# A change to a kernel

A Trainium2 kernel in Tile. Each change is traced through the code before it is run; then its result is given, and at the end why.

## The inputs

From the reference program:

~~~python
D_MODEL = 1024
BATCH = 1
SEQ = 1024
DEPTH = 1
GRID_W = 64
CTX_LEN = 256
F_GROUPS = 4
F_GROUP_DIM = 128
F_WIDTH = F_GROUPS * F_GROUP_DIM
DN_HEADS = 8
DN_HEAD_DIM = 128
DN_WIDTH = DN_HEADS * DN_HEAD_DIM
CONV_K = 3
CHUNK = 64
N_DIR = 2
IN_SPLITS = (F_WIDTH, F_WIDTH, 3 * DN_WIDTH, DN_WIDTH, N_DIR * DN_HEADS, N_DIR * DN_HEADS, D_MODEL, D_MODEL)
IN_COLS = sum(IN_SPLITS)
IN_OFFSETS = tuple(int(o) for o in np.cumsum(IN_SPLITS)[:-1])
DEEPNORM_ALPHA = (2 * DEPTH) ** 0.25
DEEPNORM_BETA = (8 * DEPTH) ** -0.25
EPS = 1e-6
kernel_name = 'hybrid_fourier_deltanet_dit'
_drawn_inputs = setup_inputs
def setup_inputs(seed: int = 0) -> dict:
    key = jax.random.key(seed)
    ks = jax.random.split(key, 17)
    f32 = jnp.float32
    def nrm(k, shape, scale):
        return jax.random.normal(k, shape, f32) * scale
    x = nrm(ks[0], (BATCH, SEQ, D_MODEL), 1.0)
    c = nrm(ks[1], (BATCH, D_MODEL), 1.0)
    ctx = nrm(ks[2], (BATCH, CTX_LEN, D_MODEL), 1.0)
    c_ctx = nrm(ks[3], (D_MODEL,), 1.0)
    w_mod = nrm(ks[4], (DEPTH, D_MODEL, 3 * D_MODEL), 0.5 * D_MODEL ** -0.5)
    b_mod = nrm(ks[5], (DEPTH, 3 * D_MODEL), 0.02)
    w_in = nrm(ks[6], (DEPTH, D_MODEL, IN_COLS), D_MODEL ** -0.5)
    conv_w = nrm(ks[7], (DEPTH, CONV_K, 3 * DN_WIDTH), CONV_K ** -0.5)
    a_log = jnp.log(jax.random.uniform(ks[8], (DEPTH, N_DIR, DN_HEADS), f32, 1.0, 16.0))
    dt = jnp.exp(jax.random.uniform(ks[9], (DEPTH, N_DIR, DN_HEADS), f32, math.log(1e-3), math.log(1e-1)))
    dt_bias = dt + jnp.log(-jnp.expm1(-dt))
    dn_norm_w = 1.0 + nrm(ks[10], (DEPTH, DN_HEAD_DIM), 0.02)
    w_dn_out = nrm(ks[11], (DEPTH, DN_WIDTH, D_MODEL), DEEPNORM_BETA * DN_WIDTH ** -0.5)
    w_fmix = nrm(ks[12], (DEPTH, F_GROUPS, F_GROUP_DIM, F_GROUP_DIM), F_GROUP_DIM ** -0.5)
    w_f_out = nrm(ks[13], (DEPTH, F_WIDTH, D_MODEL), DEEPNORM_BETA * F_WIDTH ** -0.5)
    w_out = nrm(ks[14], (DEPTH, D_MODEL, D_MODEL), DEEPNORM_BETA * D_MODEL ** -0.5)
    ln_g = 1.0 + nrm(ks[15], (DEPTH, D_MODEL), 0.02)
    ln_b = nrm(ks[16], (DEPTH, D_MODEL), 0.02)
    return {'x': x, 'c': c, 'ctx': ctx, 'c_ctx': c_ctx, 'w_mod': w_mod, 'b_mod': b_mod,
            'w_in': w_in, 'conv_w': conv_w, 'a_log': a_log, 'dt_bias': dt_bias,
            'dn_norm_w': dn_norm_w, 'w_dn_out': w_dn_out, 'w_fmix': w_fmix, 'w_f_out': w_f_out,
            'w_out': w_out, 'ln_g': ln_g, 'ln_b': ln_b}
def setup_inputs(seed=0):
    import zlib
    import numpy as np
    out = dict(_drawn_inputs(seed))
    spreads = {}
    factors = {'ctx': 8.0,
     'c_ctx': 8.0,
     'b_mod': 8.0,
     'a_log': 8.0,
     'dt_bias': 6.395,
     'dn_norm_w': 180.849,
     'ln_g': 22.608,
     'ln_b': 23.165,
     'w_fmix': 4.782,
     'w_f_out': 4.876}
    for name, (base, spread) in spreads.items():
        noise = np.random.default_rng([zlib.crc32(name.encode()), seed]).standard_normal(out[name].shape)
        drawn = base * np.exp(spread * noise) if base else spread * noise
        out[name] = jnp.asarray(drawn.astype(out[name].dtype))
    for name, factor in factors.items():
        out[name] = (out[name] * factor).astype(out[name].dtype)
    return out
~~~

## The kernel

This version passes the check below. Parts that the changes do not touch are left out, as marked.

~~~python
import itertools
from contextlib import ExitStack
import numpy as np
import concourse.bass as bass
import concourse.tile as tile
from concourse import mybir
F32 = mybir.dt.float32
F32R = mybir.dt.float32r
BF16 = mybir.dt.bfloat16
I32 = mybir.dt.int32
AF = mybir.ActivationFunctionType
ALU = mybir.AluOpType
PSUM = bass.MemoryType.PSUM
DRAM = bass.MemoryType.DRAM
P = 128
D = 1024
NT = 1024
NX = 256
KT = D // P
HEADS = 8
NCH = NT // P
NXC = NX // P
NU = NCH + NXC
GROUPS = (range(0, 4), range(4, 8), range(8, NU))
RATE = 1.5
GA, GB, EY, GATE1 = 0.3, 0.0021, 0.6, True
TAKE = (2, 2, 2, 2, 2, 1, 1, 4)
EPS = 1e-6
ALPHA = 2.0 ** 0.25
NEG = -1e30
QSCALE = 128.0 ** -0.5
BLK_FVAL, BLK_FGATE, BLK_Q, BLK_K, BLK_V, BLK_DG, BLK_RF, BLK_RD, BLK_BD = 0, 4, 8, 16, 24, 32, 40, 48, 56
class Net:
    def __init__(self, tc, es, a, out, dbg=None):
        self.tc, self.es, self.a, self.out = tc, es, a, out
        self.nc = tc.nc
        self.dbg = dbg or {}
    def pool(self, name, bufs=1, es=None, **kw):
        return (es or self.es).enter_context(self.tc.tile_pool(name=name, bufs=bufs, **kw))
    def dump(self, name, ap, idx=None):
        if name in self.dbg:
            dst = self.dbg[name]
            if idx is not None:
                dst = dst[idx]
            if ap.dtype == F32R:
                ap = ap.bitcast(F32)
            self.nc.sync.dma_start(out=dst, in_=ap)
    def rsqrt(self, pool, x, shape, tag):
        v = self.nc.vector
        y = pool.tile(shape, F32, tag=tag + "y", name=tag + "y")
        t = pool.tile(shape, F32, tag=tag + "t", name=tag + "t")
# ... lines 52 to 59 left out
        return y
    def split(self, x, hi, lo, eng=None):
        self.nc.scalar.copy(out=hi, in_=x)
        (eng or self.nc.gpsimd).tensor_tensor(out=lo, in0=x, in1=hi.bitcast(F32), op=ALU.subtract)
    def turns(self):
        self.turn = not self.turn
        return self.nc.vector if self.turn else self.nc.gpsimd
    def mm3(self, ps, lh, ll, rh, rl, first, last):
        mm = self.nc.tensor.matmul
        mm(ps, lhsT=lh, rhs=rh, start=first, stop=False)
        mm(ps, lhsT=lh, rhs=rl, start=False, stop=False)
        mm(ps, lhsT=ll, rhs=rh, start=False, stop=last)
    def constants(self):
        nc, a = self.nc, self.a
        c = self.cpool
        def parts(tile, spec):
            at, r = 0, []
            for n, pat, kw in spec:
                ap = tile[:, at:at + n]
                at += n
                r.append(ap.rearrange(pat, **kw) if pat else ap)
            return r
        di = ("p (d i) -> p d i", dict(d=2))
        self.cst = c.tile([P, a["cst"].shape[1]], F32, name="cst")
# ... lines 84 to 86 left out
        self.cst0 = self.start.tile([P, a["cst0"].shape[1]], F32, name="cst0")
# ... lines 88 to 91 left out
        self.ident_b = c.tile([P, P], BF16, name="ident_b")
        nc.vector.tensor_copy(out=self.ident_b, in_=self.ident)
        self.mask = c.tile([P, 2, P], BF16, name="mask")
        nc.vector.tensor_copy(out=self.mask, in_=mask)
        self.sel = c.tile([64, 16], F32R, name="sel")
        for r in (0, 32):
            nc.vector.tensor_copy(out=self.sel[r:r + 32], in_=self.ident[r:r + 32, r:r + 16])
    def psums(self):
        self.ps_main = self.pool("ps_main", 2, space=PSUM)
        self.ps_s = self.pool("ps_s", 4, space=PSUM)
    def main(self):
        return self.ps_main.tile([P, NT], F32, tag="main", name="main")
    def s(self):
        return self.ps_s.tile([P, 512], F32, tag="s", name="s")
    def weight(self, src, k=KT):
        raw = self.wp.tile([P, KT, P], F32, tag="wraw", name="wraw")
        hi = self.wp.tile([P, KT, P], F32R, tag="whi", name="whi")
        lo = self.wp.tile([P, KT, P], F32R, tag="wlo", name="wlo")
        self.nc.sync.dma_start(out=raw[:, :k], in_=src)
        self.split(raw[:, :k], hi[:, :k], lo[:, :k], self.turns() if self.both else None)
        return hi, lo
    def latent(self, src, rhs, k, done):
        def job(w):
            hi, lo = w
            rh, rl = rhs
            ps = self.main()
            for kt in range(k):
                for half in range(2):
                    s = slice(512 * half, 512 * half + 512)
                    self.mm3(ps[:, s], hi[:, kt], lo[:, kt], rh[:, kt, s], rl[:, kt, s], kt == 0, kt == k - 1)
                yield 1.3
            done(ps)
        return src, k, job
    def win(self, blk, done):
        return self.latent(self.a["win"][blk], (self.hh, self.hl), KT, done)
    def winx(self, blk, done):
        def job(w):
            hi, lo = w
            ps = self.s()[:, :NX]
            for kt in range(KT):
                self.mm3(ps, hi[:, kt], lo[:, kt], self.xh[:, kt], self.xl[:, kt], kt == 0, kt == KT - 1)
            yield 2.6
            done(ps)
        return self.a["win"][blk], KT, job
    def plain(self, f):
        def job(w):
            f()
            yield 0.0
        return None, 0, job
# ... lines 141 to 143 left out
        def fetch(i):
            for j in range(i, len(jobs)):
                if jobs[j][0] is not None:
                    if j not in ahead:
                        ahead[j] = self.weight(jobs[j][0], jobs[j][1])
                    return
# ... lines 150 to 155 left out
    def weave(self, lead, fill, rate):
        owed = 0.0
        for t in lead:
            owed += t * rate
            while owed > 0:
                q = next(fill, None)
                if q is None:
                    owed = float("-inf")
                    break
                owed -= q
    def pe_add(self, x, n, erow, ec):
        nc = self.nc
        ps = self.s()
        for r in range(2):
            nc.tensor.matmul(ps[64 * r:64 * r + 64], lhsT=self.ident[0:16, 2 * n + r:2 * n + r + 1].to_broadcast([16, 64]),
                             rhs=erow, start=True, stop=True)
        nc.vector.tensor_tensor(out=x[:, 0:512], in0=ps, in1=x[:, 0:512], op=ALU.add)
        nc.gpsimd.tensor_tensor(out=x[:, 512:], in0=x[:, 512:], in1=ec, op=ALU.add)
    def codes(self, pool):
        er = pool.tile([16, 512], F32, name="er")
        ec = pool.tile([P, 512], F32, name="ec")
        self.nc.scalar.dma_start(out=er, in_=self.a["er"])
        self.nc.scalar.dma_start(out=ec, in_=self.a["ec"])
        return er, ec
    def head(self, first):
        nc, a = self.nc, self.a
        v, act, gp = nc.vector, nc.scalar, nc.gpsimd
        hp = self.hpool
        self.hh = hp.tile([P, KT, NT], F32R, tag="hh", name="hh")
        self.hl = hp.tile([P, KT, NT], F32R, tag="hl", name="hl")
        self.xh = self.start.tile([P, KT, NX], F32R, name="xh")
        self.xl = self.start.tile([P, KT, NX], F32R, name="xl")
        with ExitStack() as es:
            sp = self.pool("ln", 1, es)
            t = sp.tile([P, KT, 2], F32, name="silt")
            cs = sp.tile([P, KT, 2], F32, name="cs")
# ... lines 192 to 195 left out
            xT = sp.tile([P, KT, NT + NX], F32, name="xT")
            def tiles(k, src):
                x = sp.tile([P, D], F32, tag="x", name=f"x{k}", bufs=8)
                nc.sync.dma_start(out=x, in_=src)
                return x
            def normalise(xs):
                m = len(xs)
                st = sp.tile([P, m, 2, 6], F32, tag=f"st{m}", name="st", bufs=2)
                mv = sp.tile([P, m, 2], F32, tag=f"mv{m}", name="mv", bufs=2)
# ... lines 205 to 208 left out
                ve = sp.tile([P, m], F32, tag=f"ve{m}", name="ve", bufs=2)
                v.tensor_scalar(out=ve, in0=mv[:, :, 1], scalar1=EPS, scalar2=None, op0=ALU.add)
                rs = self.rsqrt(sp, ve, [P, m], f"lnr{m}")
                nb = sp.tile([P, m], F32, tag=f"nb{m}", name="nb", bufs=2)
# ... lines 213 to 219 left out
            def transposed(xs, off):
                m = len(xs) * P
                for kt in range(KT):
                    ps = self.s()[:, :m]
                    for i, x in enumerate(xs):
                        nc.tensor.transpose(out=ps[:, i * P:(i + 1) * P], in_=x[:, kt * P:(kt + 1) * P],
                                            identity=self.ident)
                    act.copy(out=xT[:, kt, off:off + m], in_=ps)
# ... lines 228 to 230 left out
            for g in range(4):
                if g == 1:
                    ws = [self.weight(a["win"][b]) for b in first]
                for k2 in range(KT):
                    w = sp.tile([P, 512], F32, tag="wmod", name="wmod", bufs=5)
                    nc.sync.dma_start(out=w, in_=a["wm"][g][:, k2])
                    wm.append(w)
            mod = sp.tile([P, 4, 2, 2, 2], F32, name="mod")
            def modulation(g):
# ... lines 240 to 242 left out
                row = sp.tile([2, 512], F32, tag="mrow", name="mrow")
# ... lines 244 to 252 left out
            def modulate(g):
                m = mod[:, g]
                for kt in (2 * g, 2 * g + 1):
                    for s, cols, hi, lo in ((0, slice(0, NT), self.hh, self.hl), (1, slice(NT, NT + NX), self.xh, self.xl)):
                        x = xT[:, kt, cols]
                        v.tensor_scalar(out=x, in0=x, scalar1=m[:, kt % 2, 1, s:s + 1], scalar2=m[:, kt % 2, 0, s:s + 1],
                                        op0=ALU.mult, op1=ALU.add)
                        self.split(x, hi[:, kt], lo[:, kt], self.turns())
            def begin(g):
                for kt in (2 * g, 2 * g + 1):
                    for ps, (wh, wl) in zip(out, ws):
                        for half in range(2):
                            c = slice(512 * half, 512 * half + 512)
                            self.mm3(ps[:, c], wh[:, kt], wl[:, kt], self.hh[:, kt, c], self.hl[:, kt, c],
                                     kt == 0, kt == KT - 1)
# ... lines 268 to 292 left out
    def tables(self, bd, sp):
        nc = self.nc
        v, act, gp = nc.vector, nc.scalar, nc.gpsimd
        NC = NCH + NXC
# ... lines 297 to 304 left out
        t = lambda nm: sp.tile(sh, F32, name=nm)
        keep = lambda nm: g.tile(sh, F32, name=nm)
# ... lines 307 to 324 left out
        ea = sp.tile([P, 16], F32, name="ea")
# ... lines 326 to 329 left out
        G, Gl = t("G"), t("Gl")
# ... lines 331 to 342 left out
        self.grow = g.tile([64, NC * P], F32R, name="grow")
        nc.vector.memset(self.grow.bitcast(F32), 0.0)
        for c0 in range(0, NC, 4):
# ... lines 346 to 354 left out
    def conv(self, pool, ps, blk, dst, n, view=lambda x: x, bufs=4):
        v, act = self.nc.vector, self.nc.scalar
        w = lambda i: self.cw[:, blk:blk + 1, i]
        x = pool.tile([P, n], F32, tag="tmp", name="cv", bufs=bufs)
        act.mul(out=x, in_=ps, mul=w(1))
        v.scalar_tensor_tensor(out=x[:, 1:], in0=ps[:, :n - 1], scalar=w(0), in1=x[:, 1:], op0=ALU.mult, op1=ALU.add)
        v.scalar_tensor_tensor(out=x[:, :n - 1], in0=ps[:, 1:], scalar=w(2), in1=x[:, :n - 1], op0=ALU.mult, op1=ALU.add)
        t = pool.tile([P, n], F32, tag="tmp", name="th", bufs=bufs)
        act.activation(out=t, in_=x, func=AF.Tanh, scale=0.5)
        v.scalar_tensor_tensor(out=dst, in0=view(t), scalar=1.0, in1=view(x), op0=ALU.add, op1=ALU.mult)
    def silu2(self, pool, ps, tag, bufs):
        v, act = self.nc.vector, self.nc.scalar
        t = pool.tile([P, NT], F32, tag=tag, name="silu2", bufs=bufs)
        act.activation(out=t, in_=ps, func=AF.Tanh, scale=0.5)
        v.scalar_tensor_tensor(out=t, in0=t, scalar=1.0, in1=ps, op0=ALU.add, op1=ALU.mult)
        return t
    def context_jobs(self, pool):
        jobs = []
        for h in range(HEADS):
            for i, blk in enumerate((BLK_K, BLK_V)):
                def done(ps, h=h, i=i, blk=blk):
                    o = pool.tile([P, NX], F32, tag="cx", name="cx", bufs=2)
                    self.conv(pool, ps, blk + h - BLK_Q, o, NX, bufs=3)
                    self.nc.scalar.dma_start(out=self.kvx[h][:, i], in_=o)
                jobs.append(self.winx(blk + h, done))
        return jobs
    def tok(self, src, units):
        ps = self.s()
        for i, u in enumerate(units):
            self.nc.tensor.transpose(out=ps[:, i * P:(i + 1) * P], in_=src(u), identity=self.ident)
        return ps
    def norms(self, ps, units, ss):
        for i, u in enumerate(units):
            junk = self.dn.tile([P, P], F32, tag="junk", name="junk")
            self.nc.scalar.activation(out=junk, in_=ps[:, i * P:(i + 1) * P], func=AF.Square, accum_out=ss[:, u:u + 1])
    def qkv_jobs(self, h, G):
        nc, dn = self.nc, self.dn
        v, act, gp = nc.vector, nc.scalar, nc.gpsimd
        ch = lambda x: x.rearrange("p (c i) -> p c i", i=P)
        def begin():
            G.kq = dn.tile([P, NCH, 2, P], F32, tag="kq", name="kq", bufs=2)
            G.x = dn.tile([P, 2, NX], F32, tag="kvx", name="kvx", bufs=2)
            nc.scalar.dma_start(out=G.x, in_=self.kvx[h])
            G.k = lambda u: G.kq[:, u, 0] if u < NCH else G.x[:, 0, (u - NCH) * P:(u - NCH + 1) * P]
            G.q = lambda u: G.kq[:, u, 1]
            G.ss = dn.tile([P, 2, NU], F32, tag="ss", name="ss", bufs=2)
            G.vt = dn.tile([P, NU, P], F32, tag="vt", name="vt", bufs=2)
            G.small = lambda nm, shape: dn.tile(shape, F32, tag=nm, name=nm, bufs=2)
        def k_done(ps):
            begin()
            self.conv(dn, ps, 8 + h, G.kq[:, :, 0], NT, ch)
            G.ktok = dn.tile([P, NU, P], F32, tag="ktok", name="ktok")
            for us in GROUPS:
                pk = self.tok(G.k, us)
                self.norms(pk, us, G.ss[:, 0])
                n = len(us)
                v.tensor_copy(out=G.ktok[:, us[0]:us[0] + n], in_=pk[:, :n * P].rearrange("p (u e) -> p u e", u=n))
        def q_done(ps):
# ... lines 413 to 428 left out
        def v_done(ps):
            vT = dn.tile([P, NT], F32, tag="tmp", name="vT", bufs=4)
            self.conv(dn, ps, 16 + h, vT, NT)
            src = lambda u: vT[:, u * P:(u + 1) * P] if u < NCH else G.x[:, 1, (u - NCH) * P:(u - NCH + 1) * P]
            for us in GROUPS:
                pv = self.tok(src, us)
                for i, u in enumerate(us):
                    act.mul(out=G.vt[:, u], in_=pv[:, i * P:(i + 1) * P], mul=G.sv[:, u:u + 1])
        return [self.win(BLK_K + h, k_done), self.win(BLK_Q + h, q_done), self.win(BLK_V + h, v_done)]
    def deltanet(self, h, G, side):
        nc, dn = self.nc, self.dn
        v, act, gp = nc.vector, nc.scalar, nc.gpsimd
        col = lambda t, d, u: t[:, 8 * d + h, u:u + 1]
        zp = G.zp = dn.tile([P, 2, NU + NCH, P], F32, tag="zp", name="zp")
        for u0 in range(0, NU, 2):
            us = range(u0, u0 + 2)
            W = 2 if u0 < NCH else 1
            E = []
            for d in range(2):
                e = dn.tile([P, 2, P], F32, tag="E", name="E", bufs=4)
                ps = self.s()[:, :2 * P]
                nc.tensor.matmul(ps, lhsT=self.sel[:, 8 * d + h:8 * d + h + 1].to_broadcast([64, P]),
                                 rhs=self.grow[:, u0 * P:(u0 + 2) * P], start=True, stop=False)
                nc.tensor.matmul(ps, lhsT=self.ident_b, rhs=self.mask[:, d].unsqueeze(1).to_broadcast([P, 2, P]),
                                 start=False, stop=True)
                for i, u in enumerate(us):
                    act.activation(out=e[:, i], in_=ps[:, i * P:(i + 1) * P], func=AF.Exp, bias=col(self.nG, d, u))
                E.append(e)
            ps2 = self.s()
            for i, u in enumerate(us):
                ps = ps2[:, i * W * P:(i + 1) * W * P]
                nc.tensor.matmul(ps, lhsT=G.k(u), rhs=G.kq[:, u].rearrange("p a i -> p (a i)") if W == 2 else G.k(u),
                                 start=True, stop=True)
                for d in range(2):
                    o = zp[:, d, u:u + NU + 1:NU] if W == 2 else zp[:, d, u:u + 1]
                    v.scalar_tensor_tensor(out=o, in0=ps.rearrange("p (a i) -> p a i", a=W), scalar=G.c[:, d, u:u + 1],
                                           in1=E[d][:, i].unsqueeze(1).to_broadcast([P, W, P]), op0=ALU.mult, op1=ALU.mult)
            yield EY
        G.kdec = dn.tile([P, 2, NU, P], F32, tag="kdec", name="kdec")
        yield from self.inverse(G, side)
        for d in range(2):
            gp.tensor_tensor(out=G.kdec[:, d], in0=G.ktok, in1=G.ce[:, d].unsqueeze(2).to_broadcast([P, NU, P]), op=ALU.mult)
        yield from self.scan(h, G)
    def inverse(self, G, side):
        nc, dn = self.nc, self.dn
        v, act, gp = nc.vector, nc.scalar, nc.gpsimd
        mm = nc.tensor.matmul
        zp = G.zp
        Q = [slice(32 * b, 32 * b + 32) for b in range(4)]
        H = [slice(0, 64), slice(64, 128)]
        blk = lambda d, r, c: zp[r, d, :NU, c]
        C = self.C
        for b in range(4):
            act.copy(out=C[Q[b], 0:NU], in_=blk(0, Q[b], Q[b]))
            v.transpose(out=C[Q[b], NU:2 * NU], in_=blk(1, Q[b], Q[b]))
        X = dn.tile([P, 32, 32], F32, tag="X", name="X")
        turned = C.rearrange("p u c -> p c u")
        v.transpose(out=X, in_=turned)
        yield 2.5
        for l in range(30, 0, -1):
            w = 31 - l
            B = dn.tile([P, 240], F32, tag="B", name="B")[:, :w * l].rearrange("p (c r) -> p c r", r=l)
            v.tensor_tensor(out=B, in0=X[:, l + 1:, l:l + 1].to_broadcast([P, w, l]),
                            in1=X[:, l:l + 1, :l].to_broadcast([P, w, l]), op=ALU.mult)
            v.tensor_tensor(out=X[:, l + 1:, :l], in0=X[:, l + 1:, :l], in1=B, op=ALU.subtract)
            next(side, None)
            yield GA + GB * w * l
        v.memset(X.rearrange("p c r -> p (c r)")[:, ::33], -1.0)
        v.transpose(out=turned, in_=X)
        Ct = dn.tile([P, 2 * NU, 32], F32, tag="Ct", name="Ct")
        flat = lambda x: x.rearrange("p u i -> p (u i)")
        v.transpose(out=flat(Ct), in_=flat(C[:, :2 * NU]))
        V = lambda d, r, u: C[r, u] if d == 0 else Ct[r, NU + u]
        Vt = lambda d, r, u: Ct[r, u] if d == 0 else C[r, NU + u]
        for b in range(4):
            act.copy(out=blk(0, Q[b], Q[b]), in_=C[Q[b], 0:NU])
            act.copy(out=blk(1, Q[b], Q[b]), in_=Ct[Q[b], NU:])
        yield 4.0
        y1, y2 = self.s()[:, :32 * NU], self.s()[:, :32 * NU]
        Y = dn.tile([P, 32, 32], F32, tag="X", name="Y")[:, :NU]
        pairs = ((0, 0, 1), (0, 2, 3), (1, 1, 0), (1, 3, 2))
        for u in range(NU):
            for d, i, j in pairs:
                mm(y1[Q[j], 32 * u:32 * u + 32], lhsT=zp[Q[i], d, u, Q[j]], rhs=Vt(d, Q[i], u), start=True, stop=True)
        act.copy(out=Y, in_=y1.rearrange("p (u i) -> p u i", u=NU))
        yield 0.6
        for u in range(NU):
            for d, i, j in pairs:
                mm(y2[Q[i], 32 * u:32 * u + 32], lhsT=Y[Q[j], u], rhs=V(d, Q[j], u), start=True, stop=True)
        y2v = y2.rearrange("p (u i) -> p u i", u=NU)
        for d, i, j in pairs:
            act.copy(out=blk(d, Q[i], Q[j]), in_=y2v[Q[i]])
        T = self.T64
        gp.tensor_copy(out=T[Q[0], :, 0:32], in_=Ct[Q[0], 0:NU])
        gp.tensor_copy(out=T[Q[1], :, 32:64], in_=Ct[Q[1], 0:NU])
        gp.tensor_copy(out=T[Q[2], :, 0:32], in_=C[Q[2], NU:2 * NU])
        gp.tensor_copy(out=T[Q[3], :, 32:64], in_=C[Q[3], NU:2 * NU])
        v.transpose(out=T[Q[1], :, 0:32], in_=blk(0, Q[0], Q[1]))
        v.transpose(out=T[Q[2], :, 32:64], in_=blk(1, Q[3], Q[2]))
        yield 2.0
        pairs = ((0, 0, 1), (1, 1, 0))
        for us in (range(0, 8), range(8, NU)):
            n, u0 = len(us), us[0]
            y1, y2 = self.s()[:, :64 * n], self.s()[:, :64 * n]
            Y = dn.tile([P, 32, 32], F32, tag="X", name="Y")[:, :16].rearrange("p (u a) i -> p u (a i)", a=2)[:, :n]
            for u in us:
                for d, i, j in pairs:
                    o = 64 * (u - u0)
                    mm(y1[H[j], o:o + 64], lhsT=zp[H[i], d, u, H[j]], rhs=T[H[i], u], start=True, stop=True)
            act.copy(out=Y, in_=y1.rearrange("p (u i) -> p u i", u=n))
            yield 0.6
            for u in us:
                for d, i, j in pairs:
                    o = 64 * (u - u0)
                    mm(y2[H[i], o:o + 64], lhsT=Y[H[j], u - u0], rhs=zp[H[j], d, u, H[j]], start=True, stop=True)
            y2v = y2.rearrange("p (u i) -> p u i", u=n)
            for d, i, j in pairs:
                act.copy(out=zp[H[i], d, u0:u0 + n, H[j]], in_=y2v[H[i]])
            yield 0.6
    def scan(self, h, G):
        nc, dn = self.nc, self.dn
        v, act = nc.vector, nc.scalar
        mm = nc.tensor.matmul
        zp = G.zp
        col = lambda t, d, u: t[:, 8 * d + h, u:u + 1]
        acc = G.acc = dn.tile([P, NCH, P], F32, tag="acc", name="acc")
        S = [dn.tile([P, P], F32, tag=f"S{d}", name=f"S{d}") for d in range(2)]
        seen = set()
        for t in range(NU):
            us = [(NCH + t, NU - 1 - t) if t < NXC else (t - NXC, NU - 1 - t)][0]
            new, last = t == 0, t == NU - 1
            R = {}
            for d, u in enumerate(us):
                if new:
                    R[d] = G.vt[:, u]
                    continue
                ps = self.s()[:, :P]
                mm(ps, lhsT=G.k(u), rhs=S[d], start=True, stop=True)
                R[d] = dn.tile([P, P], F32, tag="R", name="R", bufs=4)
                v.scalar_tensor_tensor(out=R[d], in0=ps, scalar=col(self.eG, d, u), in1=G.vt[:, u],
                                       op0=ALU.mult, op1=ALU.subtract)
            yield 0.4
            qs = {}
            if t >= NXC:
                qs2 = self.s()
                for d, u in enumerate(us):
                    qs[d] = qs2[:, d * P:(d + 1) * P]
                    mm(qs[d], lhsT=G.q(u), rhs=S[d], start=True, stop=True)
            y = {}
            for d, u in enumerate(us):
                ps = self.s()[:, :P]
                mm(ps, lhsT=zp[:, d, u], rhs=R[d], start=True, stop=True)
                y[d] = zp[:, d, u]
                act.mul(out=y[d], in_=ps, mul=-1.0) if new else act.copy(out=y[d], in_=ps)
            for d, u in enumerate(us):
                if d not in qs:
                    continue
                if u not in seen:
                    act.mul(out=acc[:, u], in_=qs[d], mul=col(self.eG, d, u))
                else:
                    v.scalar_tensor_tensor(out=acc[:, u], in0=qs[d], scalar=col(self.eG, d, u), in1=acc[:, u],
                                           op0=ALU.mult, op1=ALU.add)
            yield 0.4
            if not last:
                for d, u in enumerate(us):
                    ps = self.s()[:, :P]
                    mm(ps, lhsT=G.kdec[:, d, u], rhs=y[d], start=True, stop=True)
                    if new:
                        v.tensor_copy(out=S[d], in_=ps)
                    else:
                        v.scalar_tensor_tensor(out=S[d], in0=S[d], scalar=col(self.egl, d, u), in1=ps,
                                               op0=ALU.mult, op1=ALU.add)
            for d, u in enumerate(us):
                if t < NXC:
                    continue
                if u in seen:
                    ps = self.s()[:, :P]
                    for e in range(2):
                        mm(ps, lhsT=zp[:, e, NU + u], rhs=zp[:, e, u], start=e == 0, stop=e == 1)
                    v.tensor_tensor(out=acc[:, u], in0=ps, in1=acc[:, u], op=ALU.add)
                seen.add(u)
            yield 0.4
        self.dump("oraw", acc, h)
    def finish(self, h, G):
        nc, dn, acc = self.nc, self.dn, G.acc
        v, act = nc.vector, nc.scalar
        so, s2 = G.small("so", [P, NCH]), G.small("s2", [P, NCH])
        for u in range(NCH):
            junk = dn.tile([P, P], F32, tag="junk", name="junk")
            act.activation(out=junk, in_=acc[:, u], func=AF.Square, accum_out=so[:, u:u + 1])
            if u % 2:
                yield
        v.tensor_tensor(out=s2, in0=G.sq, in1=G.sq, op=ALU.mult)
        v.scalar_tensor_tensor(out=so, in0=so, scalar=1.0 / P, in1=s2, op0=ALU.mult, op1=ALU.mult)
        v.tensor_scalar(out=so, in0=so, scalar1=EPS, scalar2=None, op0=ALU.add)
        yield
        f = self.rsqrt(dn, so, [P, NCH], "orms")
        v.scalar_tensor_tensor(out=f, in0=G.sq, scalar=0.5, in1=f, op0=ALU.mult, op1=ALU.mult)
        yield
        for u in range(NCH):
            act.mul(out=acc[:, u], in_=acc[:, u], mul=f[:, u:u + 1])
            if u % 2:
                yield
        og = G.gate
        for us in GROUPS[:2]:
            ps = self.tok(lambda u: acc[:, u], us)
            s = slice(us[0] * P, us[0] * P + 512)
            v.scalar_tensor_tensor(out=og[:, s], in0=ps, scalar=self.nw, in1=og[:, s], op0=ALU.mult, op1=ALU.mult)
            yield
        nc.sync.dma_start(out=self.og[h], in_=og)
        self.dump("og", og, h)
    def fourier_jobs(self, sp):
        nc, a = self.nc, self.a
        v, act, gp = nc.vector, nc.scalar, nc.gpsimd
        tab = sp.tile([P, 4, 2, 257], F32, name="tab")
        nc.scalar.dma_start(out=tab, in_=a["ftab"])
        row = sp.tile([1, 257], F32, name="frow")
        nc.scalar.dma_start(out=row, in_=a["frow"])
        wf = sp.tile([P, 4, P], F32, tag="fxe", name="wfm")
        nc.scalar.dma_start(out=wf, in_=a["wfm"])
        cwg = sp.tile([P, 4, 2, P], F32, name="cwg")
        fh = sp.tile([P, 4, NT], F32R, name="fh")
        fl = sp.tile([P, 4, NT], F32R, name="fl")
        gates = {}
        def mixers():
            for g in range(4):
                for t in range(2):
                    ps = self.s()[:, :P]
                    nc.tensor.matmul(ps, lhsT=self.dft[:, t], rhs=wf[:, g], start=True, stop=True)
                    v.tensor_copy(out=cwg[:, g, t], in_=ps)
        def mix(g, ps):
            u = sp.tile([P, NT], F32, tag="fu", name="fu", bufs=2)
            act.copy(out=u, in_=ps)
            xe = sp.tile([P, 513], F32, tag="fxe", name="fxe")
            xo = sp.tile([P, 512], F32, tag="fxo", name="fxo")
            gp.tensor_copy(out=xe[:, 0:1], in_=u[:, 0:1])
            gp.tensor_copy(out=xe[:, 512:513], in_=u[:, 512:513])
            gp.memset(xo[:, 0:1], 0.0)
            v.tensor_tensor(out=xe[:, 1:512], in0=u[:, 1:512], in1=u[:, 1023:512:-1], op=ALU.add)
            v.tensor_tensor(out=xo[:, 1:512], in0=u[:, 1:512], in1=u[:, 1023:512:-1], op=ALU.subtract)
            f = sp.tile([P, 4, 257], F32, tag="ff", name="ff")
            v.tensor_tensor(out=f[:, 0, 0:256], in0=xe[:, 0:256], in1=xe[:, 512:256:-1], op=ALU.add)
            gp.tensor_copy(out=f[:, 0, 256:257], in_=xe[:, 256:257])
            gp.tensor_tensor(out=f[:, 1, 0:256], in0=xe[:, 0:256], in1=xe[:, 512:256:-1], op=ALU.subtract)
            gp.tensor_copy(out=f[:, 2, 0:1], in_=xo[:, 0:1])
            v.tensor_tensor(out=f[:, 2, 1:256], in0=xo[:, 1:256], in1=xo[:, 511:256:-1], op=ALU.subtract)
            v.tensor_tensor(out=f[:, 3, 0:255], in0=xo[:, 1:256], in1=xo[:, 511:256:-1], op=ALU.add)
            gp.tensor_copy(out=f[:, 3, 255:256], in_=xo[:, 256:257])
            ab = sp.tile([P, 4, 2, P], F32, tag="fab", name="fab")
            for s in range(4):
                ps = self.s()[:, :2 * P]
                for j in range(2):
                    nc.tensor.matmul(ps[:, j * P:(j + 1) * P], lhsT=f[:, s, j * P:(j + 1) * P],
                                     rhs=cwg[:, g, s // 2], start=True, stop=True)
                act.copy(out=ab[:, s], in_=ps.rearrange("p (j e) -> p j e", j=2))
            arow = sp.tile([1, P], F32, tag="arow", name="arow")
            ps = self.s()[:, :P]
            nc.tensor.matmul(ps[0:1], lhsT=f[:, 0, 256:257], rhs=cwg[:, g, 0], start=True, stop=True)
            v.tensor_copy(out=arow, in_=ps[0:1])
            y = sp.tile([P, NT], F32, tag="fy", name="fy")
            for par in range(2):
                n = 256 if par else 257
                pp, pq = self.s()[:, :n], self.s()[:, :256]
                for j in range(2):
                    nc.tensor.matmul(pp, lhsT=ab[:, par, j], rhs=tab[:, par, j, :n], start=j == 0, stop=par == 1 and j == 1)
                if not par:
                    nc.tensor.matmul(pp, lhsT=arow, rhs=row, start=False, stop=True)
                for j in range(2):
                    nc.tensor.matmul(pq, lhsT=ab[:, 2 + par, j], rhs=tab[:, 2 + par, j, :256], start=j == 0, stop=j == 1)
                qs = sp.tile([P, 256], F32, tag="fq", name="fq")
                act.copy(out=qs, in_=pq)
                if par:
                    v.tensor_tensor(out=y[:, 1:512:2], in0=pp, in1=qs, op=ALU.subtract)
                    v.tensor_tensor(out=y[:, 1023:512:-2], in0=pp, in1=qs, op=ALU.add)
                else:
                    v.tensor_tensor(out=y[:, 0:512:2], in0=pp[:, :256], in1=qs, op=ALU.subtract)
                    v.tensor_copy(out=y[:, 512:513], in_=pp[:, 256:257])
                    v.tensor_tensor(out=y[:, 1022:512:-2], in0=pp[:, 1:256], in1=qs[:, 1:], op=ALU.add)
            gp.tensor_tensor(out=y, in0=y, in1=gates.pop(g), op=ALU.mult)
            self.dump("fy", y, g)
            self.split(y, fh[:, g], fl[:, g])
        def gate(g, ps):
            gates[g] = self.silu2(sp, ps, "fg", 2)
        def out(nb, ps):
            t = sp.tile([P, NT], F32, tag="fg", name="yf", bufs=2)
            act.copy(out=t, in_=ps)
            nc.scalar.dma_start(out=self.yf[nb], in_=t)
        jobs = [self.plain(mixers)]
        for g in range(4):
            if g:
                jobs.append(self.win(BLK_FGATE + g, lambda ps, g=g: gate(g, ps)))
            jobs.append(self.win(BLK_FVAL + g, lambda ps, g=g: mix(g, ps)))
        outs = [self.latent(a["wfo"][nb], (fh, fl), 4, lambda ps, nb=nb: out(nb, ps)) for nb in range(KT)]
        return jobs, outs, gate
    def gate_job(self, h, G):
        def done(ps):
            G.gate = self.silu2(self.dn, ps, "gate", 1)
        return self.win(BLK_DG + h, done)
    def merge_jobs(self, n):
        v, act = self.nc.vector, self.nc.scalar
        def rf(ps):
            t = self.dn.tile([P, NT], F32, tag="tmp", name="rf", bufs=4)
            y = self.dn.tile([P, NT], F32, tag="tmp", name="rfy", bufs=4)
            self.nc.sync.dma_start(out=y, in_=self.yf[n])
            act.activation(out=t, in_=ps, func=AF.Tanh, scale=0.5)
            v.scalar_tensor_tensor(out=y, in0=t, scalar=1.0, in1=y, op0=ALU.add, op1=ALU.mult)
            self.nc.sync.dma_start(out=self.af[n], in_=y)
        def rd(ps):
            t = self.dn.tile([P, NT], F32, tag="tmp", name="rd", bufs=4)
            act.activation(out=t, in_=ps, func=AF.Tanh, scale=0.5)
            self.nc.sync.dma_start(out=self.td[n], in_=t)
        return [self.win(BLK_RF + n, rf), self.win(BLK_RD + n, rd)]
    def gate_rows(self, sp):
        nc, a = self.nc, self.a
        v, act = nc.vector, nc.scalar
        t = sp.tile([P, KT], F32, name="gt")
        acc = sp.tile([P, D], F32, tag="fg", name="gacc", bufs=2)
        g = sp.tile([P, D], F32, tag="fg", name="gx", bufs=2)
        ones = sp.tile([P, P], F32, name="ones")
# ... lines 748 to 751 left out
        brow = sp.tile([1, D], F32, tag="fy", name="brow")
        nc.scalar.dma_start(out=brow, in_=a["bg"])
        for kt in range(KT):
            w = self.wp.tile([P, D], F32, tag="wraw", name="wgate")
# ... lines 756 to 766 left out
    def heads_out(self):
        a = self.a
        oh = self.oh = self.hpool.tile([P, KT, NT], F32R, tag="hh", name="oh")
        ol = self.ol = self.hpool.tile([P, KT, NT], F32R, tag="hl", name="ol")
        self.wd = [self.weight(a["wdo"][nb]) for nb in range(2)]
        self.pd = [self.main() for _ in range(2)]
        for i in range(HEADS - 1):
            self.split(self._load(self.wp, "wraw", self.og[i], 2), oh[:, i], ol[:, i], self.turns())
            for nb in range(2):
                self.out_step(nb, i)
                yield 1.3
    def out_step(self, nb, kt):
        hi, lo = self.wd[nb]
        for half in range(2):
            s = slice(512 * half, 512 * half + 512)
            self.mm3(self.pd[nb][:, s], hi[:, kt], lo[:, kt], self.oh[:, kt, s], self.ol[:, kt, s], kt == 0, kt == KT - 1)
    def tail(self):
        nc, a = self.nc, self.a
        v, act, gp = nc.vector, nc.scalar, nc.gpsimd
        self.both = True
        with ExitStack() as es:
            sp = self.pool("z", 1, es)
            zh = [sp.tile([P, NT], F32R, name=f"zh{k}") for k in range(KT)]
            zl = [sp.tile([P, NT], F32R, name=f"zl{k}") for k in range(KT)]
            i = HEADS - 1
            self.split(self._load(self.wp, "wraw", self.og[i], 2), self.oh[:, i], self.ol[:, i], v)
            def merged(nb, ps):
                af = self._load(sp, "t", self.af[nb], 4)
                td = self._load(sp, "t", self.td[nb], 4)
                v.scalar_tensor_tensor(out=td, in0=td, scalar=1.0, in1=ps, op0=ALU.add, op1=ALU.mult)
                gp.tensor_tensor(out=td, in0=af, in1=td, op=ALU.add)
                self.split(td, zh[nb], zl[nb], v)
            for nb in range(2):
# ... lines 800 to 804 left out
            wh = self.hpool.tile([P, KT, D], F32R, tag="hh", name="wh")
            wl = self.hpool.tile([P, KT, D], F32R, tag="hl", name="wl")
            for kt in range(KT):
                self.split(self._load(self.wp, "wraw", a["wo"][kt], 2), wh[:, kt], wl[:, kt], self.turns())
            lng = sp.tile([P, D], F32, name="lng")
            lnb = sp.tile([P, D], F32, name="lnb")
            gx = sp.tile([P, D], F32, name="gx")
# ... lines 812 to 814 left out
            er, ec = self.codes(sp)
            halves = [slice(0, 512), slice(512, D)]
            for i in range(NCH):
                x = self._load(sp, "t", a["x"][i], 4)
                self.pe_add(x, i, er, ec)
                ps = self.main()
                tk = slice(i * P, (i + 1) * P)
                steps = [(kt, s) for kt in range(KT) for s in range(2)]
                if i >= 2:
# ... lines 824 to 827 left out
                y = self.wp.tile([P, D], F32, tag="wraw", name="yr")
                st = sp.tile([P, 2, 6], F32, tag="st", name="st", bufs=2)
                mv = sp.tile([P, 2], F32, tag="mv", name="mv", bufs=2)
# ... lines 831 to 835 left out
                ve = sp.tile([P, 1], F32, tag="ve", name="ve", bufs=2)
                v.tensor_scalar(out=ve, in0=mv[:, 1:2], scalar1=EPS, scalar2=None, op0=ALU.add)
                rs = self.rsqrt(sp, ve, [P, 1], "fin")
                for c in halves:
                    v.scalar_tensor_tensor(out=y[:, c], in0=y[:, c], scalar=mv[:, 0:1], in1=lng[:, c],
                                           op0=ALU.subtract, op1=ALU.mult)
                for c in halves:
                    v.scalar_tensor_tensor(out=y[:, c], in0=y[:, c], scalar=rs, in1=lnb[:, c],
                                           op0=ALU.mult, op1=ALU.add)
                    nc.sync.dma_start(out=self.out[i][:, c], in_=y[:, c])
    def _load(self, pool, tag, src, bufs):
        t = pool.tile([P, D], F32, tag=tag, name=tag, bufs=bufs)
        self.nc.sync.dma_start(out=t, in_=src)
        return t
    def run(self):
        dram = self.pool("scratch", 1, space=DRAM)
        scratch = lambda nm, n, sh=(P, NT): [dram.tile(list(sh), F32, name=f"{nm}{i}") for i in range(n)]
        self.og, self.yf, self.td, self.af = scratch("og", 8), scratch("yf", 8), scratch("td", 8), scratch("af", 8)
        self.kvx = scratch("kvx", 8, (P, 2, NX))
        self.gx = dram.tile([P, D], F32, name="gx")
        self.both, self.turn = True, False
        self.psums()
        self.cpool = self.pool("const")
# ... lines 859 to 861 left out
        with ExitStack() as es:
# ... lines 863 to 865 left out
            with ExitStack() as e2:
                sp = self.pool("four", 1, e2)
                four, outs, gate = self.fourier_jobs(sp)
                bd = sp.tile([32, NU * P], F32, tag="ff", name="bd")
                self.nc.scalar.copy(out=bd[:, :NT], in_=pbd[:32])
                gate(0, pfg)
                last = self.winx(BLK_BD, lambda ps: self.nc.scalar.copy(out=bd[:, NT:], in_=ps[:32]))
                for _ in self.stream([last]):
                    pass
                fill = self.stream(self.context_jobs(sp) + four + [self.plain(lambda: self.gate_rows(sp))] + outs)
                self.weave(self.tables(bd, sp), fill, 1.0)
                for _ in fill:
                    pass
            self.both = False
        with ExitStack() as es:
            self.dn = self.pool("dn", 1, es)
            self.T64 = self.dn.tile([P, NU, 64], F32, name="T64")
            self.nc.gpsimd.memset(self.T64, 0.0)
            self.C = self.dn.tile([P, 32, 32], F32, name="C")
            self.nc.gpsimd.memset(self.C, 0.0)
            Gs = [Head() for _ in range(HEADS)]
            for _ in self.stream(self.qkv_jobs(0, Gs[0])):
                pass
            merges = [j for n in range(KT) for j in self.merge_jobs(n)]
            side = iter(())
            for h in range(HEADS):
# ... lines 892 to 894 left out
                if h + 1 < HEADS:
                    q = self.qkv_jobs(h + 1, Gs[h + 1])
                    jobs = jobs + [self.gate_job(h, Gs[h])] + q if GATE1 else jobs+q[:1]+ [self.gate_job(h, Gs[h])] + q[1:]
                else:
                    jobs += [self.gate_job(h, Gs[h])]
                fill = self.stream(jobs)
                if h + 1 == HEADS:
                    fill = itertools.chain(fill, self.heads_out())
                self.weave(self.deltanet(h, Gs[h], side), fill, RATE)
                for _ in side:
                    pass
# ... lines 906 to 913 left out
def body(tc, a, out, dbg=None):
    with ExitStack() as es:
        Net(tc, es, a, out, dbg).run()
def constants():
# ... lines 918 to 945 left out
    return cst, cst0, ftab, frow, enc(16), np.tile(enc(64), (2, 1))
# ... lines 947 to 970 left out
def kernel(**inputs):
    import concourse.bacc as bacc
    from concourse.bass_utils import run_bass_kernel_spmd
    arrays = pack(**inputs)
    nc = bacc.Bacc("TRN2", target_bir_lowering=False, num_devices=1)
    a = {k: nc.dram_tensor("in_" + k, v.shape, F32, kind="ExternalInput").ap() for k, v in arrays.items()}
    out = nc.dram_tensor("out_x", (NCH, P, D), F32, kind="ExternalOutput").ap()
    with tile.TileContext(nc) as tc:
        body(tc, a, out)
    r = run_bass_kernel_spmd(nc, [{"in_" + k: v for k, v in arrays.items()}], core_ids=[0])
    return r.results[0]["out_x"].reshape(1, NT, D)
~~~

## The check

Each version is built for the chip and then run in the instruction-level simulator with its race detector on. The run must end, and the outputs must be finite and agree with the reference within bounds. A version can fail by a data race, a semaphore race, a deadlock, NaN or inf, wrong values, a read of memory that it has not written, or a refusal by the build. The simulator fills memory that was never written with NaN and refuses most reads of bytes that still belong to an earlier tile. Tile gives a tile its slot at its first write; tiles of one tag take their slots in the order in which the code first writes them, while other ready work may be reordered; a deadlock over slots is found when the kernel is built. The race detector takes semaphore waits and drains, with what follows from them, as order. Queue order serves between TensorE's matmuls and transposes, except in the row-tile case below; on another engine it does not order a compute instruction's write after an earlier compute instruction's read, whatever the distance. It also counts as data races, when nothing orders them, two engines on one PSUM bank and 32-partition quadrant, reads included; two matmuls from different row tiles of one tiling mode into one bank and quadrant; and two Pool instructions in which different Q7 cores both read or both write the same 16 partitions, the cores being counted from each operand's start partition. A wait on an engine's compute instruction covers its earlier compute instructions. Most reads of SBUF or PSUM bytes last written under another tensor's name are refused, padding included.

## Change 1, to the kernel above

~~~diff
--- before.py
+++ after.py
@@ -22,8 +22,10 @@
 NXC = NX // P
 NU = NCH + NXC
 GROUPS = (range(0, 4), range(4, 8), range(8, NU))
-RATE = 1.5
+RATE = 1.4
 GA, GB, EY, GATE1 = 0.3, 0.0021, 0.6, True
+CY, M1, M2, M3, M4, M5, SY = 1.3, 1.0, 0.6, 1.3, 0.6, 0.6, 0.4
+CUTS = {6: (0, 6), 10: (6, 10)}
 TAKE = (2, 2, 2, 2, 2, 1, 1, 4)
 EPS = 1e-6
 ALPHA = 2.0 ** 0.25
@@ -463,36 +465,47 @@
                     o = zp[:, d, u:u + NU + 1:NU] if W == 2 else zp[:, d, u:u + 1]
                     v.scalar_tensor_tensor(out=o, in0=ps.rearrange("p (a i) -> p a i", a=W), scalar=G.c[:, d, u:u + 1],
                                            in1=E[d][:, i].unsqueeze(1).to_broadcast([P, W, P]), op0=ALU.mult, op1=ALU.mult)
+            if u0 + 2 in CUTS:
+                self.collect(G, *CUTS[u0 + 2])
             yield EY
         G.kdec = dn.tile([P, 2, NU, P], F32, tag="kdec", name="kdec")
         yield from self.inverse(G, side)
         for d in range(2):
             gp.tensor_tensor(out=G.kdec[:, d], in0=G.ktok, in1=G.ce[:, d].unsqueeze(2).to_broadcast([P, NU, P]), op=ALU.mult)
         yield from self.scan(h, G)
+    def collect(self, G, lo, hi):
+        v, act, C = self.nc.vector, self.nc.scalar, self.C
+        for b in range(4):
+            r = slice(32 * b, 32 * b + 32)
+            act.copy(out=C[r, lo:hi], in_=G.zp[r, 0, lo:hi, r])
+            v.transpose(out=C[r, NU + lo:NU + hi], in_=G.zp[r, 1, lo:hi, r])
     def inverse(self, G, side):
         nc, dn = self.nc, self.dn
         v, act, gp = nc.vector, nc.scalar, nc.gpsimd
         mm = nc.tensor.matmul
-        zp = G.zp
+        zp, C = G.zp, self.C
         Q = [slice(32 * b, 32 * b + 32) for b in range(4)]
         H = [slice(0, 64), slice(64, 128)]
         blk = lambda d, r, c: zp[r, d, :NU, c]
-        C = self.C
-        for b in range(4):
-            act.copy(out=C[Q[b], 0:NU], in_=blk(0, Q[b], Q[b]))
-            v.transpose(out=C[Q[b], NU:2 * NU], in_=blk(1, Q[b], Q[b]))
         X = dn.tile([P, 32, 32], F32, tag="X", name="X")
         turned = C.rearrange("p u c -> p c u")
         v.transpose(out=X, in_=turned)
-        yield 2.5
+        yield CY
         for l in range(30, 0, -1):
-            w = 31 - l
-            B = dn.tile([P, 240], F32, tag="B", name="B")[:, :w * l].rearrange("p (c r) -> p c r", r=l)
-            v.tensor_tensor(out=B, in0=X[:, l + 1:, l:l + 1].to_broadcast([P, w, l]),
-                            in1=X[:, l:l + 1, :l].to_broadcast([P, w, l]), op=ALU.mult)
-            v.tensor_tensor(out=X[:, l + 1:, :l], in0=X[:, l + 1:, :l], in1=B, op=ALU.subtract)
+            sets = []
+            for par in range(2):
+                c0 = l + 1 + (l + 1 + par) % 2
+                w = len(range(c0, 32, 2))
+                if w:
+                    B = dn.tile([P, 128], F32, tag="B", name="B", bufs=2)[:, :w * l].rearrange("p (c r) -> p c r", r=l)
+                    sets.append((B, c0, w))
+            for B, c0, w in sets:
+                v.tensor_tensor(out=B, in0=X[:, c0::2, l:l + 1].to_broadcast([P, w, l]),
+                                in1=X[:, l:l + 1, :l].to_broadcast([P, w, l]), op=ALU.mult)
+            for B, c0, w in sets:
+                v.tensor_tensor(out=X[:, c0::2, :l], in0=X[:, c0::2, :l], in1=B, op=ALU.subtract)
             next(side, None)
-            yield GA + GB * w * l
+            yield GA + GB * (31 - l) * l
         v.memset(X.rearrange("p c r -> p (c r)")[:, ::33], -1.0)
         v.transpose(out=turned, in_=X)
         Ct = dn.tile([P, 2 * NU, 32], F32, tag="Ct", name="Ct")
@@ -500,10 +513,7 @@
         v.transpose(out=flat(Ct), in_=flat(C[:, :2 * NU]))
         V = lambda d, r, u: C[r, u] if d == 0 else Ct[r, NU + u]
         Vt = lambda d, r, u: Ct[r, u] if d == 0 else C[r, NU + u]
-        for b in range(4):
-            act.copy(out=blk(0, Q[b], Q[b]), in_=C[Q[b], 0:NU])
-            act.copy(out=blk(1, Q[b], Q[b]), in_=Ct[Q[b], NU:])
-        yield 4.0
+        yield M1
         y1, y2 = self.s()[:, :32 * NU], self.s()[:, :32 * NU]
         Y = dn.tile([P, 32, 32], F32, tag="X", name="Y")[:, :NU]
         pairs = ((0, 0, 1), (0, 2, 3), (1, 1, 0), (1, 3, 2))
@@ -511,21 +521,20 @@
             for d, i, j in pairs:
                 mm(y1[Q[j], 32 * u:32 * u + 32], lhsT=zp[Q[i], d, u, Q[j]], rhs=Vt(d, Q[i], u), start=True, stop=True)
         act.copy(out=Y, in_=y1.rearrange("p (u i) -> p u i", u=NU))
-        yield 0.6
+        for b in range(4):
+            v.tensor_copy(out=blk(0, Q[b], Q[b]), in_=C[Q[b], 0:NU])
+            act.copy(out=blk(1, Q[b], Q[b]), in_=Ct[Q[b], NU:])
+        yield M2
         for u in range(NU):
             for d, i, j in pairs:
                 mm(y2[Q[i], 32 * u:32 * u + 32], lhsT=Y[Q[j], u], rhs=V(d, Q[j], u), start=True, stop=True)
+        T = dn.tile([P, NU * 32], F32, tag="T", name="T")
+        v.transpose(out=T[Q[1]], in_=y2[Q[0]])
+        v.transpose(out=T[Q[2]], in_=y2[Q[3]])
         y2v = y2.rearrange("p (u i) -> p u i", u=NU)
         for d, i, j in pairs:
             act.copy(out=blk(d, Q[i], Q[j]), in_=y2v[Q[i]])
-        T = self.T64
-        gp.tensor_copy(out=T[Q[0], :, 0:32], in_=Ct[Q[0], 0:NU])
-        gp.tensor_copy(out=T[Q[1], :, 32:64], in_=Ct[Q[1], 0:NU])
-        gp.tensor_copy(out=T[Q[2], :, 0:32], in_=C[Q[2], NU:2 * NU])
-        gp.tensor_copy(out=T[Q[3], :, 32:64], in_=C[Q[3], NU:2 * NU])
-        v.transpose(out=T[Q[1], :, 0:32], in_=blk(0, Q[0], Q[1]))
-        v.transpose(out=T[Q[2], :, 32:64], in_=blk(1, Q[3], Q[2]))
-        yield 2.0
+        yield M3
         pairs = ((0, 0, 1), (1, 1, 0))
         for us in (range(0, 8), range(8, NU)):
             n, u0 = len(us), us[0]
@@ -534,9 +543,14 @@
             for u in us:
                 for d, i, j in pairs:
                     o = 64 * (u - u0)
-                    mm(y1[H[j], o:o + 64], lhsT=zp[H[i], d, u, H[j]], rhs=T[H[i], u], start=True, stop=True)
+                    near, far = (Q[0], Q[1]) if d == 0 else (Q[3], Q[2])
+                    a, b = (o, o + 32) if d == 0 else (o + 32, o)
+                    t = T[far, 32 * u:32 * u + 32]
+                    mm(y1[H[j], a:a + 32], lhsT=zp[near, d, u, H[j]], rhs=Vt(d, near, u), start=True, stop=False)
+                    mm(y1[H[j], a:a + 32], lhsT=zp[far, d, u, H[j]], rhs=t, start=False, stop=True)
+                    mm(y1[H[j], b:b + 32], lhsT=zp[far, d, u, H[j]], rhs=Vt(d, far, u), start=True, stop=True)
             act.copy(out=Y, in_=y1.rearrange("p (u i) -> p u i", u=n))
-            yield 0.6
+            yield M4
             for u in us:
                 for d, i, j in pairs:
                     o = 64 * (u - u0)
@@ -544,7 +558,7 @@
             y2v = y2.rearrange("p (u i) -> p u i", u=n)
             for d, i, j in pairs:
                 act.copy(out=zp[H[i], d, u0:u0 + n, H[j]], in_=y2v[H[i]])
-            yield 0.6
+            yield M5
     def scan(self, h, G):
         nc, dn = self.nc, self.dn
         v, act = nc.vector, nc.scalar
@@ -567,7 +581,7 @@
                 R[d] = dn.tile([P, P], F32, tag="R", name="R", bufs=4)
                 v.scalar_tensor_tensor(out=R[d], in0=ps, scalar=col(self.eG, d, u), in1=G.vt[:, u],
                                        op0=ALU.mult, op1=ALU.subtract)
-            yield 0.4
+            yield SY
             qs = {}
             if t >= NXC:
                 qs2 = self.s()
@@ -588,7 +602,7 @@
                 else:
                     v.scalar_tensor_tensor(out=acc[:, u], in0=qs[d], scalar=col(self.eG, d, u), in1=acc[:, u],
                                            op0=ALU.mult, op1=ALU.add)
-            yield 0.4
+            yield SY
             if not last:
                 for d, u in enumerate(us):
                     ps = self.s()[:, :P]
@@ -607,7 +621,7 @@
                         mm(ps, lhsT=zp[:, e, NU + u], rhs=zp[:, e, u], start=e == 0, stop=e == 1)
                     v.tensor_tensor(out=acc[:, u], in0=ps, in1=acc[:, u], op=ALU.add)
                 seen.add(u)
-            yield 0.4
+            yield SY
         self.dump("oraw", acc, h)
     def finish(self, h, G):
         nc, dn, acc = self.nc, self.dn, G.acc
@@ -879,8 +893,6 @@
             self.both = False
         with ExitStack() as es:
             self.dn = self.pool("dn", 1, es)
-            self.T64 = self.dn.tile([P, NU, 64], F32, name="T64")
-            self.nc.gpsimd.memset(self.T64, 0.0)
             self.C = self.dn.tile([P, 32, 32], F32, name="C")
             self.nc.gpsimd.memset(self.C, 0.0)
             Gs = [Head() for _ in range(HEADS)]
~~~

### Trace

1. The hunks, in order.
- Constants: `RATE` 1.5 to 1.4, named yield weights, `CUTS = {6: (0, 6), 10: (6, 10)}`. `RATE` and the yield weights alter how `weave` interleaves fill jobs.
- `deltanet`: calls `collect` after `u0 = 4` and `u0 = 8`.
- New `collect`: ScalarE copies and VectorE transposes from `zp` diagonal blocks into `C`.
- `inverse` start: the gather loop into `C` is removed.
- Elimination loop: split by row parity, tag "B" becomes `[P, 128]` with `bufs=2`.
- Write-back of the diagonal blocks of `zp` moves after the first `y1` matmuls; direction 0 moves to VectorE.
- New tile `T`, `[P, 320]`, tag "T", filled by two `v.transpose` reads of PSUM tile `y2`; the GpSimd fills of `T64` go.
- 64-level `y1`: one K=64 matmul becomes three K=32 matmuls into one PSUM "s" tile.
- `scan`: yield constants of the same value.
- `run`: `T64` and its memset are removed.

2. `collect`. The loop runs `u0 = 0, 2, 4, 6, 8`. At `u0 = 4` units 0..5 of `zp` are written and `collect(0, 6)` reads `zp[r, d, 0:6, r]`. At `u0 = 8` units 6..9 are written (8 and 9 with `W = 1`, `zp[:, d, u:u + 1]`) and `collect(6, 10)` reads them. Together `C[:, 0:10]` and `C[:, 10:20]` are covered; rows 20..31 come from `memset(self.C, 0.0)` or the previous head's `v.transpose(out=turned, in_=X)`. `C` and `zp` are tiles, so Tile orders these writes after the previous head's reads. The operands are SBUF, 32 partitions, starting at multiples of 32. Coverage is complete.

3. Parity split. `l = 30`: par 0 gives `c0 = 31 + 31 % 2 = 32`, `w = 0`, skipped; par 1 gives `c0 = 31`, `w = 1`, 30 elements. `l = 15`: par 0 gives `c0 = 16`, `w = 8`, 120 elements; par 1 gives `c0 = 17`, `w = 8`, 120. `l = 16`: `c0 = 18`, `w = 7`, 112; `c0 = 17`, `w = 8`, 128, exactly the tile width. `l = 17`: `c0 = 18`, `w = 7`, 119. `l = 1`: `c0 = 2` and `3`, `w = 15` each. Does any product exceed 128? `l = 14` gives `c0 = 15`, `w = 9`, 126, and `l = 13` gives `w = 9`, 117, so 128 is the peak. Two "B" tiles are live at once and `bufs=2` holds both. Rows `l + 1..31` are each updated once, and row `l` and column `l` are not written in the step, so the values equal the old ones.

4. Moved write-back. The 32-level `y1` matmuls read `zp[Q[i], d, u, Q[j]]` with `i != j` and `Vt` from `C`/`Ct`; none reads a diagonal block. The first reader of diagonal blocks is `rhs=zp[H[j], d, u, H[j]]`, traced well after the moved copies. The move is harmless.

5. `T`. The code now reads:
`v.transpose(out=T[Q[1]], in_=y2[Q[0]])`, `v.transpose(out=T[Q[2]], in_=y2[Q[3]])`, then `act.copy(out=blk(d, Q[i], Q[j]), in_=y2v[Q[i]])` for quadrants 0, 2, 1, 3. VectorE and ScalarE both read quadrants 0 and 3 of the bank of `y2`. Is that a bank conflict? Tile serialises a same-bank pair of two different engines within one tensor, and `y2` is one tile, so a wait stands between them. `y2[Q[0]]` holds the pair `(0, 0, 1)` and `y2[Q[3]]` the pair `(1, 3, 2)`, the same blocks the old transposes took from `zp`. Whether the builder accepts a PSUM source for `v.transpose` is open: the Trainium skill does not say. Only `T[Q[1]]` and `T[Q[2]]` are written, and `t = T[far, ...]` reads `far = Q[1]` or `Q[2]`, so no unwritten byte is read.

6. The 32-level matmuls as a baseline for row tiles. With pairs `(0,0,1), (0,2,3), (1,1,0), (1,3,2)`, row tiles 0, 2, 1, 3 write `y1` quadrants 1, 3, 0, 2. Each quadrant of the bank receives one row tile only, so the row-tile rule is never touched there. The old 64-level form likewise sent rows `H[0]` to `y1[H[1]]` and rows `H[1]` to `y1[H[0]]`, one row tile per quadrant.

7. The new 64-level matmuls, first trip: `us = range(0, 8)`, `u = 0`, `o = 0`, `d, i, j = 0, 0, 1`, `near = Q[0]`, `far = Q[1]`, `a = 0`, `b = 32`.
- `mm(y1[H[1], 0:32], lhsT=zp[0:32, 0, 0, 64:128], rhs=Ct[0:32, 0], start=True, stop=False)`: row tile at partition 0, K = 32, M = 64.
- `mm(y1[H[1], 0:32], lhsT=zp[32:64, 0, 0, 64:128], rhs=T[32:64, 0:32], start=False, stop=True)`: row tile at partition 32, same K and M.
- `mm(y1[H[1], 32:64], lhsT=zp[32:64, ...], rhs=Ct[32:64, 0], start=True, stop=True)`: row tile 32 again.
The Trainium skill, TensorE: Matmul & The Clock Gate, states that the row position follows the start partition of `lhsT`/`rhs` and that matmuls in distinct row groups run concurrently. The first two matmuls are therefore different row tiles of one tiling mode, writing the same bank, quadrants 2 and 3, the same 32 columns. What orders them? Both are TensorE instructions, which Tile gives queue order only, and the check rejects queue order across row tiles. No instruction of another engine, no wait and no drain lies between the two lines. The Trainium skill, PSUM — Partial Sum Buffer, records this pair as a bank collision that software must prevent. This is a data race, present on any schedule.

8. The other trips repeat it. For `d = 1`, `near = Q[3]` (row tile 96) and `far = Q[2]` (row tile 64) both write `y1[H[0], 32:64]`, quadrants 0 and 1. At `u = 1` row tile 0 writes columns 64:96 directly behind row tile 32 of `u = 0` in quadrants 2 and 3. The last trip, `u = 9`, `o = 64`, has the same pairs.

9. Values, were the order enforced. The old `T[Q[0]]` was `[Ct, 0]` and `T[Q[1]]` was `[transposed block, Ct]`; columns 0:32 sum near and far, columns 32:64 take far only, matching the three matmuls. The accumulation group closes before the next `start=True` clears the bank's written-bits, and data stays. All of `y1[:, :64 * n]` is written before `act.copy(out=Y, ...)`. The arithmetic is sound.

10. Space and weave. `T64` held 2560 bytes a partition and `T` holds 1280; "B" goes from 960 to 1024 bytes, so the pool shrinks. The changed weights shift where fill jobs take "s" slots among `y1`, `y2`; `stream` and part of `run` are left out, so a slot deadlock cannot be traced from the printed lines.

11. Weighing. A build refusal of the PSUM-source transpose or a slot deadlock would be met earlier, but neither follows from a printed line. The row-tile collision of step 7 is certain and is reached in the first head's `inverse`, with no earlier fault found. The forecast is a data race on the PSUM bank of `y1` between row tiles 0 and 32.

Verdict before the run: it fails with a data race (chance of passing: 6 in 100).

### Result

The version failed with a data race.

~~~text
PsumBankConflict: PSUM bank conflict (core 0): PE WRITE(s_3418) and the earlier PE WRITE(s_3418) both use PSUM bank 6, partitions 64-95, and nothing orders them: the earlier instruction is PE instruction #1749 and engine PE is only synchronized with PE instructions through #1746. PSUM collision: two Tensor Engine matmuls from different row tiles (stationary operands at SBUF partitions 0 and 32, tiling mode 32x64) write the same PSUM bank quadrant (partitions 64-127 and 64-127) without ordering. The PE array runs different row tiles of one tiling mode concurrently; on trn2 this is NRT error 1004 (PSUM_COLLISION) at 4 or more fp32 columns per matmul and silently wrong sums at 1-2 columns.
Prior Instruction I-3421 :  PE Matmult out=[dt.float32@s_3418_set+32768:[[512, 64], [1, 32]]] in=[dt.float32@Ct_3299_set:[[640, 32], [1, 32]], dt.float32@zp_2803_set+64:[[4608, 32], [1, 64]]] start_tensor_calc=True stop_tensor_calc=False tile_size=(32, 64) tile_position=(0, 64) 
Current Instruction I-3422 :  PE Matmult wait:S[DVE_49]>=474 out=[dt.float32@s_3418_set+32768:[[512, 64], [1, 32]]] in=[dt.float32@T_3405_set+10240:[[320, 32], [1, 32]], dt.float32@zp_2803_set+147520:[[4608, 32], [1, 64]]] start_tensor_calc=False stop_tensor_calc=True tile_size=(32, 64) tile_position=(32, 64) 
~~~

## Trying a fix

Step 7 found this fault: in `s_3418`, I-3421 (row tile 0, `Ct`) and I-3422 (row tile 32, `T`) write bank 6, partitions 64-127. A repair must separate near and far products by bank, then add them on evacuation, which keeps the dropped `T64` and GpSimd fills out.

~~~diff
--- before.py
+++ after.py
@@ -540,4 +540,5 @@
             n, u0 = len(us), us[0]
             y1, y2 = self.s()[:, :64 * n], self.s()[:, :64 * n]
+            yn = self.s()[:, :32 * n]
             Y = dn.tile([P, 32, 32], F32, tag="X", name="Y")[:, :16].rearrange("p (u a) i -> p u (a i)", a=2)[:, :n]
             for u in us:
@@ -547,8 +548,12 @@
                     a, b = (o, o + 32) if d == 0 else (o + 32, o)
                     t = T[far, 32 * u:32 * u + 32]
-                    mm(y1[H[j], a:a + 32], lhsT=zp[near, d, u, H[j]], rhs=Vt(d, near, u), start=True, stop=False)
-                    mm(y1[H[j], a:a + 32], lhsT=zp[far, d, u, H[j]], rhs=t, start=False, stop=True)
+                    mm(yn[H[j], o // 2:o // 2 + 32], lhsT=zp[near, d, u, H[j]], rhs=Vt(d, near, u), start=True, stop=True)
+                    mm(y1[H[j], a:a + 32], lhsT=zp[far, d, u, H[j]], rhs=t, start=True, stop=True)
                     mm(y1[H[j], b:b + 32], lhsT=zp[far, d, u, H[j]], rhs=Vt(d, far, u), start=True, stop=True)
             act.copy(out=Y, in_=y1.rearrange("p (u i) -> p u i", u=n))
+            ynv = yn.rearrange("p (u i) -> p u i", u=n)
+            for d, i, j in pairs:
+                c = slice(32 * i, 32 * i + 32)
+                v.tensor_tensor(out=Y[H[j], :, c], in0=ynv[H[j]], in1=Y[H[j], :, c], op=ALU.add)
             yield M4
             for u in us:
~~~

Each bank half now has one row tile: `yn` takes 0 and 96, `y1` takes 32 and 64. The adds reach columns 0:32 of `H[1]` and 32:64 of `H[0]`, where both products belong. `yn` is a third "s" tile, but `y2` is first written after `yn` and `y1` can be released, so four slots should serve. A slot deadlock with the fill jobs, or a fault hidden behind the first, remains the smaller risk. Chance of passing: 84 in 100.

The patched version passed the check.

The pass confirms that giving near and far products separate banks removes the collision and that a third "s" tile per trip causes no slot deadlock. It is a cure: the sum moves to VectorE, with `T64` and its fills still gone. The "must" in the text before the patch is too strict, since a wait that covers the earlier matmul would also order the two row tiles in one bank. The price is accumulation in PSUM, one more "s" slot, and two adds per trip behind the copy into `Y`. The patched version was not run on a chip. The printed 32-level matmuls need no mending.

## Why change 1 failed

The rule comes from the message and from the Trainium skill, PSUM — Partial Sum Buffer: queue order does not keep different row tiles of one tiling mode apart in one bank and quadrant. Before the change, each quadrant of `y1` and `y2` received a single row tile.

A chip would be harmed (not run): at 32 fp32 columns per matmul, both sources give error 1004.

The trace in hindsight. Step 7 decided it. One clause there is false: "no wait and no drain lies between the two lines". I-3422 carries `wait:S[DVE_49]>=474`, yet TensorE is synchronized only through #1746, so #1749 stays unordered and the finding stands. The numbers of steps 2, 3, 8 and 10 recount correctly.

The build accepted the PSUM-source `v.transpose` and found no slot deadlock, settling the doubts of steps 5 and 10, the latter resting on the left-out lines of `stream` and `run`. The patched version keeps the transposes from `y2` into `T` beside the ScalarE reads, and its pass bears out the rest of the change in the simulator; it settles nothing about the chip.

To carry over. When one matmul is split along K into pieces whose operands start at different partitions, list the row tile and the PSUM bank and quadrant of each piece. Two row tiles of one tiling mode on one bank and quadrant need a wait that covers the earlier matmul or an explicit drain between them, or outputs moved to separate banks or quadrants, since TensorE queue order does not keep them apart.
